# A change to a kernel

A Trainium2 kernel in Tile for eight cores. Each change is traced through the code before it is run; then its result is given, and at the end why.

## The inputs

From the reference program:

~~~python
D_MODEL = 1024
BATCH = 1
SEQ = 512
DEPTH = 2
GRID_W = 64
CTX_LEN = 256
N_MIXERS = 2
N_MLA_LAYERS = (DEPTH + 1) // 2
N_CONV_LAYERS = DEPTH // 2
MLA_HEADS = 8
QK_NOPE = 128
QK_ROPE = 64
QK_DIM = QK_NOPE + QK_ROPE
V_DIM = 128
Q_LORA = 384
KV_LORA = 256
ROPE_FREQS = QK_ROPE // 4
ROPE_THETA = 10000.0
ATTN_SCALE = QK_DIM ** -0.5
Q_BLOCK = 128
CONV_WIDTH = 3
N_EXPERTS = 16
EC_CAPACITY = 2
D_EXPERT = 1024
EPS = 1e-6
ADA_INIT = 0.5
kernel_name = "hybrid_mla_shortconv_ecmoe_dit"
_drawn_inputs = setup_float32
def setup_float32(seed: int = 0) -> dict:
    key = jax.random.key(0)
    ks = jax.random.split(key, 24)
    def nrm(k, shape, scale):
        return jax.random.normal(k, shape, jnp.float32) * scale
    return {
        "x": nrm(ks[0], (BATCH, SEQ, D_MODEL), 1.0),
        "c": nrm(ks[1], (BATCH, D_MODEL), 1.0),
        "ctx": nrm(ks[2], (BATCH, CTX_LEN, D_MODEL), 1.0),
        "c_ctx": nrm(ks[3], (D_MODEL,), 1.0),
        "norm_mix": 1.0 + nrm(ks[4], (DEPTH, D_MODEL), 0.1),
        "norm_ffn": 1.0 + nrm(ks[5], (DEPTH, D_MODEL), 0.1),
        "ada_w": nrm(ks[6], (DEPTH, D_MODEL, 6 * D_MODEL), ADA_INIT * D_MODEL ** -0.5),
        "ada_b": nrm(ks[7], (DEPTH, 6 * D_MODEL), 0.01),
        "mla_w_in": nrm(ks[8], (N_MLA_LAYERS, D_MODEL, Q_LORA + KV_LORA + QK_ROPE), D_MODEL ** -0.5),
        "mla_q_norm": 1.0 + nrm(ks[9], (N_MLA_LAYERS, Q_LORA), 0.1),
        "mla_w_qb": nrm(ks[10], (N_MLA_LAYERS, Q_LORA, MLA_HEADS * QK_DIM), Q_LORA ** -0.5),
        "mla_kv_norm": 1.0 + nrm(ks[11], (N_MLA_LAYERS, KV_LORA), 0.1),
        "mla_w_kvb": nrm(ks[12], (N_MLA_LAYERS, KV_LORA, MLA_HEADS * (QK_NOPE + V_DIM)), KV_LORA ** -0.5),
        "mla_q_gain": 1.0 + nrm(ks[13], (N_MLA_LAYERS, QK_DIM), 0.1),
        "mla_k_gain": 1.0 + nrm(ks[14], (N_MLA_LAYERS, QK_DIM), 0.1),
        "mla_w_out": nrm(ks[15], (N_MLA_LAYERS, MLA_HEADS * V_DIM, D_MODEL), (MLA_HEADS * V_DIM) ** -0.5),
        "conv_w_in": nrm(ks[16], (N_CONV_LAYERS, D_MODEL, 3 * D_MODEL), D_MODEL ** -0.5),
        "conv_w": nrm(ks[17], (N_CONV_LAYERS, CONV_WIDTH, D_MODEL), CONV_WIDTH ** -0.5),
        "conv_w_out": nrm(ks[18], (N_CONV_LAYERS, D_MODEL, D_MODEL), D_MODEL ** -0.5),
        "router_w": nrm(ks[19], (DEPTH, D_MODEL, N_EXPERTS), D_MODEL ** -0.5),
        "exp_w_gate": nrm(ks[20], (DEPTH, N_EXPERTS, D_MODEL, D_EXPERT), D_MODEL ** -0.5),
        "exp_w_up": nrm(ks[21], (DEPTH, N_EXPERTS, D_MODEL, D_EXPERT), D_MODEL ** -0.5),
        "exp_w_down": nrm(ks[22], (DEPTH, N_EXPERTS, D_EXPERT, D_MODEL), D_EXPERT ** -0.5),
    }
def setup_float32(seed=0):
    import zlib
    import numpy as np
    out = dict(_drawn_inputs(seed))
    spreads = {}
    factors = {'ctx': 4.267,
     'ada_b': 3.113,
     'mla_q_norm': 8.0,
     'mla_kv_norm': 5.673,
     'mla_q_gain': 8.0,
     'mla_k_gain': 8.0,
     'norm_ffn': 4.217}
    for name, (base, spread) in spreads.items():
        noise = np.random.default_rng([zlib.crc32(name.encode()), seed]).standard_normal(out[name].shape)
        drawn = base * np.exp(spread * noise) if base else spread * noise
        out[name] = __import__('jax').numpy.asarray(drawn.astype(out[name].dtype))
    for name, factor in factors.items():
        out[name] = (out[name] * factor).astype(out[name].dtype)
    return out
def setup_inputs():
    return {k: jnp.asarray(v).astype(jnp.bfloat16) for k, v in setup_float32(0).items()}
~~~

## The kernel

This version passes the check below. Parts that the changes do not touch are left out, as marked.

~~~python
import math
from contextlib import ExitStack
import numpy as np
from concourse import mybir
import concourse.bass as bass
import concourse.tile as tile
from concourse.masks import make_identity
BF = mybir.dt.bfloat16
HF = mybir.dt.float16
F32 = mybir.dt.float32
I32 = mybir.dt.int32
ACT = mybir.ActivationFunctionType
ALU = mybir.AluOpType
AXX = mybir.AxisListType.X
RG = [list(range(8))]
EPS = 1e-6
W8 = ("core_a", "core_b", "hbm")
def input_shard_spec():
    return {
# ... lines 20 to 24 left out
        "mla_w_qb": (None, None, W8),
        "mla_w_kvb": (None, None, W8),
# ... lines 27 to 50 left out
def kernel(tc, ins, outs):
    nc = tc.nc
    es = ExitStack()
    with es:
        const = es.enter_context(tc.sbuf_pool(name="const", bufs=1))
        wp = es.enter_context(tc.sbuf_pool(name="wp", bufs=7))
        pp = es.enter_context(tc.sbuf_pool(name="pp", bufs=1))
        ps1 = es.enter_context(tc.psum_pool(name="ps1", bufs=4))
        ps2 = es.enter_context(tc.psum_pool(name="ps2", bufs=2))
        _body(tc, nc, ins, outs, const, wp, pp, ps1, ps2)
def _body(tc, nc, ins, outs, const, wp, pp, ps1, ps2):
    V, S, T, PL, SY = nc.vector, nc.scalar, nc.tensor, nc.gpsimd, nc.sync
    out = outs[0]
    pid = SY.partition_id()
    phase = ExitStack()
    sb = phase.enter_context(tc.sbuf_pool(name="sbA", bufs=1))
    tmp = phase.enter_context(tc.sbuf_pool(name="tmpA", bufs=2))
    chain = []
    def wdma(dst, src, depth=4):
        i = SY.dma_start(dst, src)
        if len(chain) >= depth:
            tc.add_manual_dep(i.ins, chain[-depth].ins.name,
                              mybir.DependencyInfo(mybir.DependencyClass.Sync, mybir.DependencyReason.DATA),
                              reason="pace")
        chain.append(i)
        return i
    def b1(name):
        return ps1.tile([128, 512], F32, name=name, tag="b1")
    def bcast(ap, n):
        sh = list(ap.shape)
        return ap.unsqueeze(len(sh)).to_broadcast(sh + [n])
    cc = const.tile([2, 128], BF, name="cc")
    SY.dma_start(cc[0:1, :], ins["c"][:, :])
    SY.dma_start(cc[1:2, :], ins["c_ctx"][:].unsqueeze(0))
# ... lines 85 to 93 stand in the diff
    S.dma_start(vecs[112:128, :], ins["norm_ffn"][:, :].rearrange("l (c p) -> (l c) p", p=128))
    vec2 = const.tile([16, 128], BF, name="vec2")
    PL.memset(vec2[:], 0.0)
    S.dma_start(vec2[0:3, :], ins["mla_q_norm"][:, :].rearrange("l (c p) -> (l c) p", p=128))
    S.dma_start(vec2[3:5, :], ins["mla_kv_norm"][:, :].rearrange("l (c p) -> (l c) p", p=128))
    S.dma_start(vec2[5:6, :], ins["mla_q_gain"][0:1, 0:128])
    S.dma_start(vec2[6:7, 0:64], ins["mla_q_gain"][0:1, 128:192])
# ... lines 101 to 109 stand in the diff
    cosq = const.tile([64, 512], F32, name="cosq")
    sinq = const.tile([64, 512], F32, name="sinq")
    S.dma_start(cosq[:], rope_d[0:64, :])
    S.dma_start(sinq[:], rope_d[64:128, :])
    cosk = const.tile([64, 64], F32, name="cosk")
    sink = const.tile([64, 64], F32, name="sink")
    SY.dma_start(cosk[:], rope_d[0:64, bass.ds(pid * 64, 64)])
    SY.dma_start(sink[:], rope_d[64:128, bass.ds(pid * 64, 64)])
    rotf = const.tile([64, 64], F32, name="rotf")
# ... lines 119 to 163 stand in the diff
    m0s = sb.tile([128, 32], F32, name="m0s")
    V.tensor_reduce(m0s[:], mps[:, 0:64].rearrange("p (f h) -> p f h", h=2), axis=AXX, op=ALU.add)
    m0r = sb.tile([128, 8, 32], F32, name="m0r")
    def exchange(dst, src, pat, kind, **sizes):
        with tc.collective(replica_groups=RG, shared_outs=[dst], sems=1) as cx:
            (recv,) = cx.sems
            inc = cx.remote_dma_broadcast_einops(dst, src, remote_sem=recv, sizes=sizes or None, **{kind: pat})
            cx.wait_inc(recv, inc, acquire=[dst])
    exchange(m0r[:], m0s[:], "R p f -> S p R f", "repeat")
    vTp = ps1.tile([128, 128], BF, name="vTp", tag="b1")
    T.transpose(vTp[:], vecs[:], ident[:])
    vT = const.tile([128, 128], F32, name="vT")
    V.tensor_copy(vT[:], vTp[:])
    v2p = ps1.tile([128, 16], BF, name="v2p", tag="b1")
    T.transpose(v2p[:], vec2[:], ident[0:16, 0:16])
    v2 = const.tile([128, 16], F32, name="v2")
    V.tensor_copy(v2[:], v2p[:])
    V.tensor_scalar(v2[:, 9:12], v2[:, 9:12], 1.0 / 16, None, op0=ALU.mult)
    gqk = const.tile([128, 1], F32, name="gqk")
    V.tensor_mul(gqk[:], v2[:, 5:6], v2[:, 7:8])
    xp = ps1.tile([128, 8, 96], BF, name="xp", tag="b1")
    for k in range(8):
        T.transpose(xp[:, k, :], xt[:, k * 128:(k + 1) * 128], ident[0:96, 0:96])
    xT = pp.tile([128, 8, 64], F32, name="xT")
    V.tensor_copy(xT[:], xp[:, :, 0:64])
    sqx = sb.tile([128, 8, 96], BF, name="sqx", tag="ta")
    S.activation(sqx[:], xp[:], ACT.Square)
    ssx = b1("ssx")
    for k in range(8):
        T.matmul(ssx[:, 0:96], onesb[:], sqx[:, k, :], start=(k == 0), stop=(k == 7))
    rx = sb.tile([128, 96], F32, name="rx")
    rsqrt(rx[:], ssx[:, 0:96], 1024)
    xr = sb.tile([128, 8, 96], F32, name="xr", tag="t3")
    V.tensor_mul(xr[:], xp[:], rx[:].unsqueeze(1).to_broadcast([128, 8, 96]))
    M0 = sb.tile([128, 16, 2], F32, name="M0")
    V.tensor_reduce(M0[:].rearrange("p j s -> p (j s)"), m0r[:].rearrange("p r f -> p f r"), axis=AXX, op=ALU.add)
    V.tensor_add(M0[:], M0[:], bcast(vT[:, 0:16], 2))
    A0 = sb.tile([128, 8, 2], F32, name="A0")
    V.scalar_tensor_tensor(A0[:], M0[:, 8:16, :], 1.0, bcast(vT[:, 96:104], 2), op0=ALU.add, op1=ALU.mult)
    hxT = sb.tile([128, 8, 96], HF, name="hxT", tag="tb")
    hxL = sb.tile([128, 8, 96], HF, name="hxL", tag="tc")
    for s, (a, b) in enumerate(((0, 64), (64, 96))):
        V.tensor_mul(xr[:, :, a:b], xr[:, :, a:b], bcast(A0[:, :, s], b - a))
        V.tensor_add(xr[:, :, a:b], xr[:, :, a:b], bcast(M0[:, 0:8, s], b - a))
    S.copy(hxT[:], xr[:])
    V.tensor_sub(hxL[:], xr[:], hxT[:])
    kvp = b1("kvp")
    kvv = kvp[:, 0:288].rearrange("p (l t) -> p l t", t=96)
# ... lines 212 to 237 stand in the diff
        V.scalar_tensor_tensor(lkf[:, l, :], kvv[:, l, :], v2[:, 3 + l:4 + l], rkv[:], op0=ALU.mult, op1=ALU.mult)
    S.copy(lkv[:, 0:2, :], lkf[:])
    V.tensor_sub(lkv[:, 3:5, :], lkf[:], lkv[:, 0:2, :])
    sph = sb.tile([128, 96], BF, name="sph", tag="sph")
    V.tensor_copy(sph[64:128, :], ssl[64:128, 96:192])
    V.tensor_copy(lkv[64:96, 2, :].bitcast(BF), sph[64:96, :])
    V.tensor_sub(lkv[96:128, 2, :].bitcast(BF), ssl[96:128, 96:192], sph[96:128, :])
    kg = sb.tile([64, 96], HF, name="kg", tag="kg")
    V.tensor_scalar(kg[:], kvv[0:64, 2, :], v2[0:64, 8:9], None, op0=ALU.mult)
    kgr = b1("kgr")
    T.matmul(kgr[0:64, 0:64], rot[:], kg[:, 0:64], start=True, stop=True)
    t1 = sb.tile([64, 64], F32, name="t1", tag="t1")
    t2 = sb.tile([64, 64], F32, name="t2", tag="t2x")
    V.tensor_mul(t1[:], kg[:, 0:64], cosk[:])
# ... lines 252 to 257 stand in the diff
        V.scalar_tensor_tensor(lqf[:, l, :], qlv[:, l, :], v2[:, l:l + 1], rql[:], op0=ALU.mult, op1=ALU.mult)
# ... lines 259 to 267 stand in the diff
    adaC = wp.tile([128, 6144], BF, name="adaC", tag="big")
    for k in range(6):
        wdma(adaC[:, k * 1024:(k + 1) * 1024], ins["ada_w"][1, :, k * 1024:(k + 1) * 1024])
    mp1 = b1("mp1")
    for j in range(32):
        T.matmul(mp1[:, 2 * j:2 * j + 2], adaB[:, j * 128:(j + 1) * 128], sc[:, 0, :], start=True, stop=True)
    for j in range(48):
# ... lines 275 to 313 stand in the diff
    def load_expert(l, e):
        r = {}
        for nm in ("gate", "up", "down"):
            r[nm] = wp.tile([128, 8, 1024], BF, name=f"w{nm}{l}{e}", tag="big")
        for nm in ("gate", "up", "down"):
            for k in range(8):
                wdma(r[nm][:, k, :], ins["exp_w_" + nm][l, e, k * 128:(k + 1) * 128, :])
        return r
    qnp = b1("qnp")
    for j in range(6):
        T.matmul(qnp[:], wq[:, j % 3, 0:128], LQ[:, j].rearrange("p r t -> p (r t)"), start=(j == 0), stop=(j == 5))
    qrp = b1("qrp")
    for j in range(6):
        T.matmul(qrp[0:64, :], wq[:, j % 3, 128:192], LQ[:, j].rearrange("p r t -> p (r t)"), start=(j == 0), stop=(j == 5))
    kp = ps2.tile([128, 2, 512], F32, name="kp", tag="b2")
    LKf = LKV[:].rearrange("p l r t -> p l (r t)")
    for h in range(2):
        for j, l in enumerate((0, 1, 3, 4)):
            T.matmul(kp[:, h, 0:384], wkv[:, j % 2, 0:128], LKf[:, l, h * 384:(h + 1) * 384], start=(j == 0), stop=(j == 3))
    vp = ps2.tile([128, 2, 512], F32, name="vp", tag="b2")
    for kt in range(6):
        for l in range(2):
            T.matmul(vp[:, kt // 3, (kt % 3) * 128:(kt % 3 + 1) * 128], LKf[:, l, kt * 128:(kt + 1) * 128], wkv[:, l, 128:256],
                     start=(l == 0), stop=(l == 1))
    Vt = sb.tile([128, 6, 128], HF, name="Vt")
    S.copy(Vt[:].rearrange("p (a b) v -> p a (b v)", a=2), vp[:, :, 0:384])
    sqk = sb.tile([128, 2, 384], F32, name="sqk", tag="t4")
    S.activation(sqk[:], kp[:, :, 0:384], ACT.Square)
    ssk = ps2.tile([128, 2, 512], F32, name="ssk", tag="b2")
    for h in range(2):
        T.matmul(ssk[:, h, 0:384], onesf[:], sqk[:, h, :], start=True, stop=False)
        T.matmul(ssk[:, h, 0:384], o64[64:128, :], LKf[64:128, 2, h * 384:(h + 1) * 384].bitcast(BF), start=False, stop=True)
    rk = sb.tile([128, 2, 384], F32, name="rk")
    rsqrt(rk[:], ssk[:, :, 0:384], 192)
    kf = sb.tile([128, 2, 384], F32, name="kf", tag="t3")
    V.scalar_tensor_tensor(kf[:], kp[:, :, 0:384], gqk[:], rk[:], op0=ALU.mult, op1=ALU.mult)
    kT = sb.tile([128, 2, 384], HF, name="kT", tag="ta")
    S.copy(kT[:], kf[:])
# ... lines 352 to 355 left out
    kr = sb.tile([128, 2, 384], HF, name="kr")
    V.tensor_copy(kr[0:64], krf[:])
    V.tensor_copy(kr[64:128], kr[0:64])
    krL = sb.tile([64, 2, 384], HF, name="krL", tag="tc")
    V.tensor_sub(krL[:], krf[:], kr[0:64])
    qT = sb.tile([128, 512], HF, name="qT")
    V.tensor_copy(qT[:], qnp[:])
    qL = sb.tile([128, 512], HF, name="qL")
    V.tensor_sub(qL[:], qnp[:], qT[:])
    sqn = sb.tile([128, 512], F32, name="sqn", tag="t2")
    S.activation(sqn[:], qnp[:], ACT.Square)
    sqr = sb.tile([64, 512], F32, name="sqr")
    S.activation(sqr[:], qrp[0:64, :], ACT.Square)
    qg = sb.tile([64, 512], HF, name="qg")
    V.tensor_scalar(qg[:], qrp[0:64, :], v2[0:64, 6:7], None, op0=ALU.mult)
    qgr = b1("qgr")
    T.matmul(qgr[0:64, :], rot[:], qg[:], start=True, stop=True)
    ssq = b1("ssq")
    for i in range(4):
        T.matmul(ssq[:, i:i + 1], sqn[:, i * 128:(i + 1) * 128], onesf[:, 0:1], start=True, stop=False)
        T.matmul(ssq[:, i:i + 1], sqr[:, i * 128:(i + 1) * 128], onesf[0:64, 0:1], start=False, stop=True)
    rq = sb.tile([128, 4], F32, name="rq")
    rsqrt(rq[:], ssq[:, 0:4], 192)
    V.tensor_scalar(rq[:], rq[:], 192.0 ** -0.5, None, op0=ALU.mult)
    u1 = sb.tile([64, 512], F32, name="u1", tag="ua")
    u2 = sb.tile([64, 512], F32, name="u2", tag="ub")
    V.tensor_mul(u1[:], qg[:], cosq[:])
    V.tensor_mul(u2[:], qgr[0:64, :], sinq[:])
    V.tensor_add(u1[:], u1[:], u2[:])
# ... lines 385 to 390 stand in the diff
        for h in range(2):
            T.matmul(sp[:, h, 0:384], qT[:, i * 128:(i + 1) * 128], kT[:, h, :], start=True, stop=False)
            T.matmul(sp[:, h, 0:384], qT[:, i * 128:(i + 1) * 128], kL[:, h, :], start=False, stop=False)
            T.matmul(sp[:, h, 0:384], qL[:, i * 128:(i + 1) * 128], kT[:, h, :], start=False, stop=False)
            T.matmul(sp[:, h, 0:384], qr[:, i * 128:(i + 1) * 128], kr[:, h, :], start=False, stop=False)
            T.matmul(sp[:, h, 0:384], qr[0:64, i * 128:(i + 1) * 128], krL[:, h, :], start=False, stop=True)
        mx = tmp.tile([128, 1], F32, name="mx", tag="mx")
        V.tensor_reduce(mx[:], sp[:, :, 0:384], axis=mybir.AxisListType.XY, op=ALU.max)
        nm = tmp.tile([128, 1], F32, name="nm", tag="nm")
        V.scalar_tensor_tensor(nm[:], mx[:], -1.0, rq[:, i:i + 1], op0=ALU.mult, op1=ALU.mult)
        pb = tmp.tile([128, 2, 384], HF, name="pb", tag="pb")
        sm = tmp.tile([128, 1], F32, name="sm", tag="sm")
        S.activation(pb[:], sp[:, :, 0:384], ACT.Exp, bias=nm[:], scale=rq[:, i:i + 1], accum_out=sm[:])
        rs = tmp.tile([128, 1], F32, name="rs", tag="rs")
        V.reciprocal(rs[:], sm[:])
        pn = tmp.tile([128, 768], HF, name="pn", tag="pn")
        V.tensor_scalar(pn[:], pb[:].rearrange("p h k -> p (h k)"), rs[:], None, op0=ALU.mult)
        ptp = ps1.tile([128, 6, 128], HF, name="ptp", tag="b1")
        for kt in range(6):
            T.transpose(ptp[:, kt, :], pn[:, kt * 128:(kt + 1) * 128], identh[:])
        pT = tmp.tile([128, 6, 128], HF, name="pT", tag="pT")
        if i % 2 == 0:
            S.copy(pT[:], ptp[:])
        else:
            V.tensor_copy(pT[:], ptp[:])
        op = ps1.tile([128, 128], F32, name="op", tag="b1")
        for kt in range(6):
            T.matmul(op[:], Vt[:, kt, :], pT[:, kt, :], start=(kt == 0), stop=(kt == 5))
        V.tensor_copy(OT[:, 2 * i:2 * i + 2, :].rearrange("p a t -> p (a t)"), op[:])
    OR = pp.tile([128, 8, 64], HF, name="OR")
    exchange(OR[:], OT[:], "R p S t -> S p R t", "rearrange")
    phase.close()
    phase = ExitStack()
    sb = phase.enter_context(tc.sbuf_pool(name="sbB", bufs=1, reuse_waits="tile"))
    tmp = phase.enter_context(tc.sbuf_pool(name="tmpB", bufs=2, reuse_waits="tile"))
    def project_residual(rhs, w, g, resid, name):
        yp = b1(name + "p")
        ypv = yp[:].rearrange("p (c t) -> p c t", t=64)
        for c in range(8):
            for k in range(8):
                T.matmul(ypv[:, c, :], w[:, k, c * 128:(c + 1) * 128], rhs[:, k, :], start=(k == 0), stop=(k == 7))
        return add_residual(ypv, g, resid, name)
    def add_residual(ypv, g, resid, name):
        t = tmp.tile([128, 8, 64], F32, name=name + "t", tag="rt")
        V.tensor_mul(t[:], ypv, bcast(g, 64))
        xo = pp.tile([128, 8, 64], F32, name=name)
        V.tensor_add(xo[:], t[:], resid[:])
        return xo
    def row_rsqrt(xx, name):
        sq = tmp.tile([128, 8, 64], BF, name=name + "sq", tag="nsq")
        S.activation(sq[:], xx[:], ACT.Square)
        sp_ = b1(name + "ss")
        for c in range(8):
            T.matmul(sp_[:, 0:64], onesb[:], sq[:, c, :], start=(c == 0), stop=(c == 7))
        r = tmp.tile([128, 64], F32, name=name + "r", tag="nr")
        rsqrt(r[:], sp_[:, 0:64], 1024)
        return r
    x1 = project_residual(OR, wo, gm[0], xT, "x1")
    def moe(l, x1, W):
        n = f"L{l}"
        r = row_rsqrt(x1, n)
        u = sb.tile([128, 8, 64], HF, name="u" + n, tag="u")
        uf = tmp.tile([128, 8, 64], F32, name="uf", tag="rt")
        V.tensor_mul(uf[:], x1[:], r[:].unsqueeze(1).to_broadcast([128, 8, 64]))
# ... lines 455 to 460 stand in the diff
        for c in range(8):
            T.matmul(lg[0:64, 16:32], uL[:, c, :], WrA[l][:, c, 0, :], start=False, stop=(c == 7))
        ls = tmp.tile([64, 16], F32, name="ls", tag="ls")
        V.tensor_add(ls[:], lg[0:64, 0:16], rb[l][:])
        V.tensor_add(ls[:], lg[0:64, 16:32], ls[:])
        lm = tmp.tile([64, 1], F32, name="lm", tag="lm")
        V.tensor_reduce(lm[:], ls[:], axis=AXX, op=ALU.max, negate=True)
        lsum = tmp.tile([64, 1], F32, name="lsum", tag="lsum")
        S.activation(ls[:], ls[:], ACT.Exp, bias=lm[:], accum_out=lsum[:])
        V.reciprocal(lsum[:], lsum[:])
        V.tensor_scalar(ls[:], ls[:], lsum[:], None, op0=ALU.mult)
        T.transpose(lg[0:16, 64:128], ls[:], identf[0:64, 0:64])
# ... lines 473 to 510 stand in the diff
        for kk in range(2):
            gp = b1(n + f"gp{kk}")
            for k4 in range(4):
                k = kk * 4 + k4
# ... lines 515 to 528 stand in the diff
                V.tensor_scalar(ohg[:, q, e, :], iota[:], rank[:, e, q:q + 1], kc[:, q, e:e + 1], op0=ALU.is_equal, op1=ALU.mult)
        otp = ps1.tile([128, 4, 128], HF, name=n + "otp", tag="b1")
        for q in range(4):
            T.transpose(otp[:, q, :], ohg[:, q].rearrange("p e s -> p (e s)"), identh[:])
        ohT = sb.tile([128, 8, 4, 16], HF, name="ohT" + n, tag="ohT")
        V.tensor_copy(ohT[:], otp[:].rearrange("s q (r p) -> s r q p", p=16))
        hT = []
        for e in range(2):
            gps, ups = b1(n + f"g{e}"), b1(n + f"u{e}")
            h_ = sb.tile([128, 8, 64], HF, name=f"hT{e}" + n, tag=f"hT{e}")
            sg = tmp.tile([128, 8, 64], F32, name="sg", tag="sg")
            for pt, wt in ((gps, W[e]["gate"]), (ups, W[e]["up"])):
                for f in range(8):
                    for k in range(8):
                        T.matmul(pt[:, f * 64:(f + 1) * 64], wt[:, k, f * 128:(f + 1) * 128], xs[:, k, e * 64:(e + 1) * 64],
                                 start=(k == 0), stop=(k == 7))
            for hf in range(2):
                S.activation(sg[:, hf * 4:(hf + 1) * 4, :].rearrange("p f t -> p (f t)"), gps[:, hf * 256:(hf + 1) * 256], ACT.Silu)
# ... lines 547 to 575 stand in the diff
    for j in range(3):
        wdma(cwi[:, :, j, :], ins["conv_w_in"][0, :, bass.ds(pid * 128 + j * 1024, 128)].rearrange("(k p) f -> p k f", p=128))
    cwo = wp.tile([128, 8, 1024], BF, name="cwo", tag="big")
    for k in range(8):
        wdma(cwo[:, k, :], ins["conv_w_out"][0, k * 128:(k + 1) * 128, :])
    W1 = [load_expert(1, 0), load_expert(1, 1)]
    r = row_rsqrt(x2, "cv")
    t = tmp.tile([128, 8, 64], F32, name="cvt", tag="rt")
    V.tensor_mul(t[:], x2[:], r[:].unsqueeze(1).to_broadcast([128, 8, 64]))
# ... lines 585 to 591 stand in the diff
    for j in range(3):
        pj = b1(f"cv{j}")
        for k in range(8):
            T.matmul(pj[:], cwi[:, k, j, :], HXv[:, k], start=(k == 0), stop=(k == 7))
        bcv.append(pj)
    bs = sb.tile([128, 512], F32, name="bs", tag="xs")
    S.copy(bs[:], bcv[0][:])
    cs = sb.tile([128, 512], F32, name="cs")
    S.copy(cs[:], bcv[1][:])
    uu = sb.tile([128, 514], F32, name="uu")
    V.memset(uu[:, 0:1], 0.0)
    V.memset(uu[:, 513:514], 0.0)
    V.tensor_mul(uu[:, 1:513], bcv[2][:], cs[:])
    yc = sb.tile([128, 512], F32, name="yc", tag="ysb")
    V.tensor_scalar(yc[:], uu[:, 0:512], v2[:, 9:10], None, op0=ALU.mult)
    V.scalar_tensor_tensor(yc[:], uu[:, 1:513], v2[:, 10:11], yc[:], op0=ALU.mult, op1=ALU.add)
    V.scalar_tensor_tensor(yc[:], uu[:, 2:514], v2[:, 11:12], yc[:], op0=ALU.mult, op1=ALU.add)
    zc = sb.tile([128, 8, 64], HF, name="zc")
    V.tensor_mul(zc[:].rearrange("p r t -> p (r t)"), yc[:], bs[:])
    zr = sb.tile([128, 8, 64], HF, name="zr")
    exchange(zr[:], zc[:], "R p S t -> S p R t", "rearrange")
    x3 = project_residual(zr, cwo, gm[1], x2, "x3")
    x4 = moe(1, x3, W1)
    xb = sb.tile([128, 8, 64], BF, name="xb")
    V.tensor_copy(xb[:], x4[:])
    fp = ps1.tile([128, 512], BF, name="fp", tag="b1")
    for c in range(8):
        h = c // 4
# ... lines 620 to 626 stand in the diff
    S.dma_start(ov[1], FO[64:128])
    phase.close()
~~~

## The check

Each version is built for the chip and then run in the instruction-level simulator with its race detector on. The run must end, and the outputs must be finite and agree with the reference within bounds. A version can fail by a data race, a semaphore race, a deadlock, NaN or inf, wrong values, a read of memory that it has not written, or a refusal by the build. The simulator fills memory that was never written with NaN and refuses most reads of bytes that still belong to an earlier tile. Tile gives a tile its slot at its first write; tiles of one tag take their slots in the order in which the code first writes them, while other ready work may be reordered; a deadlock over slots is found when the kernel is built.

## Change 1, to the kernel above

~~~diff
--- before.py
+++ after.py
@@ -85,9 +85,47 @@
     adaA = sb.tile([128, 2048], BF, name="adaA", tag="t4")
     wdma(adaA[:, 0:1024], ins["ada_w"][0, :, 0:1024])
     wdma(adaA[:, 1024:2048], ins["ada_w"][0, :, 1024:2048])
+    S.preload_act_table_set("silu_and_others")
     xt = sb.tile([96, 1024], BF, name="xt", tag="t2")
     S.dma_start(xt[0:64, :], ins["x"][0])
     S.dma_start(xt[64:96, :], ins["ctx"][0])
+    w_in = wp.tile([128, 8, 704], BF, name="w_in", tag="big")
+    for k in range(0, 8, 2):
+        wdma(w_in[:, k:k + 2, :], ins["mla_w_in"][0, k * 128:(k + 2) * 128, :].rearrange("(k p) f -> p k f", p=128))
+    wq = const.tile([128, 3, 192], BF, name="wq")
+    wdma(wq[:], ins["mla_w_qb"][0].rearrange("(k p) f -> p k f", p=128))
+    wkv = const.tile([128, 2, 256], BF, name="wkv")
+    wdma(wkv[:], ins["mla_w_kvb"][0].rearrange("(k p) f -> p k f", p=128))
+    identf = const.tile([128, 128], F32, name="identf")
+    make_identity(nc, identf[:])
+    ident = const.tile([128, 128], BF, name="ident")
+    V.tensor_copy(ident[:], identf[:])
+    identh = const.tile([128, 128], HF, name="identh")
+    V.tensor_copy(identh[:], identf[:])
+    onesb = const.tile([128, 128], BF, name="onesb")
+    PL.memset(onesb[:], 1.0)
+    onesf = const.tile([128, 128], F32, name="onesf")
+    PL.memset(onesf[:], 1.0)
+    o64 = const.tile([128, 128], BF, name="o64")
+    PL.memset(o64[:], 1.0 / 32)
+    epsT = const.tile([128, 1], F32, name="epsT")
+    PL.memset(epsT[:], EPS)
+    iota = const.tile([128, 64], HF, name="iota")
+    PL.iota(iota[:], pattern=[[1, 64]], base=0, channel_multiplier=0, allow_small_or_imprecise_dtypes=True)
+    esel = const.tile([2, 2, 128], F32, name="esel")
+    V.tensor_copy(esel[:, 0, :], identf[0:2, 0:1].to_broadcast([2, 128]))
+    V.tensor_copy(esel[:, 1, :], identf[0:2, 1:2].to_broadcast([2, 128]))
+    def rsqrt(dst, src, n, np_=128):
+        S.activation(dst, src, ACT.Ln, bias=epsT[0:np_], scale=1.0 / n)
+        S.activation(dst, dst, ACT.Exp, scale=-0.5)
+    scp = ps1.tile([128, 2], BF, name="scp", tag="b1")
+    T.transpose(scp[:], cc[:], ident[0:2, 0:2])
+    scf = const.tile([128, 2], F32, name="scf")
+    S.activation(scf[:], scp[:], ACT.Silu)
+    sc = const.tile([128, 2, 2], HF, name="sc")
+    V.tensor_copy(sc[:, :, 0], scf[:])
+    V.tensor_sub(sc[:, :, 1], scf[:], sc[:, :, 0])
+    S.preload_act_table_set("natural_log_exp_and_others")
     vecs = const.tile([128, 128], BF, name="vecs")
     S.dma_start(vecs[0:96, :], ins["ada_b"][:, :].rearrange("l (c p) -> (l c) p", p=128))
     S.dma_start(vecs[96:112, :], ins["norm_mix"][:, :].rearrange("l (c p) -> (l c) p", p=128))
@@ -101,9 +139,6 @@
     S.dma_start(vec2[7:8, :], ins["mla_k_gain"][0:1, 0:128])
     S.dma_start(vec2[8:9, 0:64], ins["mla_k_gain"][0:1, 128:192])
     S.dma_start(vec2[9:12, :], ins["conv_w"][0])
-    w_in = wp.tile([128, 8, 704], BF, name="w_in", tag="big")
-    for k in range(0, 8, 2):
-        wdma(w_in[:, k:k + 2, :], ins["mla_w_in"][0, k * 128:(k + 2) * 128, :].rearrange("(k p) f -> p k f", p=128))
     rope_d = nc.inline_tensor(_rope_tables(), name="rope_tab")
     rot_d = nc.inline_tensor(_rot_matrix(), name="rope_rot")
     idx_d = nc.inline_tensor(np.tile((511 - np.arange(512, dtype=np.int32))[None], (16, 1)), name="tok_idx")
@@ -119,45 +154,11 @@
     S.dma_start(rotf[:], rot_d[:, :])
     idxt = const.tile([16, 64], I32, name="idxt")
     SY.dma_start(idxt[:], idx_d[:, bass.ds(pid * 64, 64)])
-    wq = const.tile([128, 3, 192], BF, name="wq")
-    wdma(wq[:], ins["mla_w_qb"][0].rearrange("(k p) f -> p k f", p=128))
-    wkv = const.tile([128, 2, 256], BF, name="wkv")
-    wdma(wkv[:], ins["mla_w_kvb"][0].rearrange("(k p) f -> p k f", p=128))
     wr = const.tile([128, 2, 8, 16], BF, name="wr")
     for l in range(2):
         S.dma_start(wr[:, l], ins["router_w"][l].rearrange("(k p) e -> p k e", p=128))
-    identf = const.tile([128, 128], F32, name="identf")
-    make_identity(nc, identf[:])
-    ident = const.tile([128, 128], BF, name="ident")
-    V.tensor_copy(ident[:], identf[:])
-    identh = const.tile([128, 128], HF, name="identh")
-    V.tensor_copy(identh[:], identf[:])
-    onesb = const.tile([128, 128], BF, name="onesb")
-    PL.memset(onesb[:], 1.0)
-    onesf = const.tile([128, 128], F32, name="onesf")
-    PL.memset(onesf[:], 1.0)
-    o64 = const.tile([128, 128], BF, name="o64")
-    PL.memset(o64[:], 1.0 / 32)
-    epsT = const.tile([128, 1], F32, name="epsT")
-    PL.memset(epsT[:], EPS)
     rot = const.tile([64, 64], HF, name="rot")
     V.tensor_copy(rot[:], rotf[:])
-    iota = const.tile([128, 64], F32, name="iota")
-    PL.iota(iota[:], pattern=[[1, 64]], base=0, channel_multiplier=0, allow_small_or_imprecise_dtypes=True)
-    esel = const.tile([2, 2, 128], F32, name="esel")
-    V.tensor_copy(esel[:, 0, :], identf[0:2, 0:1].to_broadcast([2, 128]))
-    V.tensor_copy(esel[:, 1, :], identf[0:2, 1:2].to_broadcast([2, 128]))
-    def rsqrt(dst, src, n, np_=128):
-        S.activation(dst, src, ACT.Ln, bias=epsT[0:np_], scale=1.0 / n)
-        S.activation(dst, dst, ACT.Exp, scale=-0.5)
-    scp = ps1.tile([128, 2], BF, name="scp", tag="b1")
-    T.transpose(scp[:], cc[:], ident[0:2, 0:2])
-    scf = const.tile([128, 2], F32, name="scf")
-    S.activation(scf[:], scp[:], ACT.Silu)
-    sc = const.tile([128, 2, 2], HF, name="sc")
-    V.tensor_copy(sc[:, :, 0], scf[:])
-    V.tensor_sub(sc[:, :, 1], scf[:], sc[:, :, 0])
-    S.preload_act_table_set("natural_log_exp_and_others")
     mps = b1("mps")
     for j in range(16):
         T.matmul(mps[:, 4 * j:4 * j + 4], adaA[:, j * 128:(j + 1) * 128], sc[:].rearrange("p s h -> p (s h)"), start=True, stop=True)
@@ -212,26 +213,15 @@
     for l, (o, np_) in enumerate(((384, 128), (512, 128), (640, 64))):
         for k in range(16):
             T.matmul(kvv[0:np_, l, :], w_in[:, k % 8, o:o + np_], (hxT if k < 8 else hxL)[:, k % 8, :], start=(k == 0), stop=(k == 15))
-    qlp = b1("qlp")
-    qlv = qlp[:, 0:192].rearrange("p (l t) -> p l t", t=64)
-    for l in range(3):
-        for k in range(16):
-            T.matmul(qlv[:, l, :], w_in[:, k % 8, l * 128:(l + 1) * 128], (hxT if k < 8 else hxL)[:, k % 8, 0:64], start=(k == 0), stop=(k == 15))
     sqkv = sb.tile([128, 3, 96], F32, name="sqkv", tag="ua")
     S.activation(sqkv[:, 0:2, :], kvv[:, 0:2, :], ACT.Square)
     S.activation(sqkv[0:64, 2, :], kvv[0:64, 2, :], ACT.Square)
-    sqq = sb.tile([128, 3, 64], BF, name="sqq", tag="sqq")
-    S.activation(sqq[:], qlv[:], ACT.Square)
     ssl = b1("ssl")
     for l in range(2):
         T.matmul(ssl[:, 0:96], onesf[:], sqkv[:, l, :], start=(l == 0), stop=(l == 1))
     T.matmul(ssl[:, 96:192], onesf[0:64, :], sqkv[0:64, 2, :], start=True, stop=True)
-    for l in range(3):
-        T.matmul(ssl[:, 192:256], onesb[:], sqq[:, l, :], start=(l == 0), stop=(l == 2))
     rkv = sb.tile([128, 96], F32, name="rkv", tag="rkv")
     rsqrt(rkv[:], ssl[:, 0:96], 256)
-    rql = sb.tile([128, 64], F32, name="rql", tag="rql")
-    rsqrt(rql[:], ssl[:, 192:256], 384)
     lkv = sb.tile([128, 5, 96], HF, name="lkv")
     lkf = sb.tile([128, 2, 96], F32, name="lkf", tag="ub")
     for l in range(2):
@@ -252,6 +242,17 @@
     V.tensor_mul(t2[:], kgr[0:64, 0:64], sink[:])
     V.tensor_add(lkv[0:64, 2, 0:64], t1[:], t2[:])
     V.tensor_copy(lkv[0:64, 2, 64:96], kg[:, 64:96])
+    qlp = b1("qlp")
+    qlv = qlp[:, 0:192].rearrange("p (l t) -> p l t", t=64)
+    for l in range(3):
+        for k in range(16):
+            T.matmul(qlv[:, l, :], w_in[:, k % 8, l * 128:(l + 1) * 128], (hxT if k < 8 else hxL)[:, k % 8, 0:64], start=(k == 0), stop=(k == 15))
+    sqq = sb.tile([128, 3, 64], BF, name="sqq", tag="sqq")
+    S.activation(sqq[:], qlv[:], ACT.Square)
+    for l in range(3):
+        T.matmul(ssl[:, 192:256], onesb[:], sqq[:, l, :], start=(l == 0), stop=(l == 2))
+    rql = sb.tile([128, 64], F32, name="rql", tag="rql")
+    rsqrt(rql[:], ssl[:, 192:256], 384)
     lq = sb.tile([128, 6, 64], HF, name="lq")
     lqf = sb.tile([128, 3, 64], F32, name="lqf", tag="lqf")
     for l in range(3):
@@ -259,9 +260,12 @@
     S.copy(lq[:, 0:3, :], lqf[:])
     V.tensor_sub(lq[:, 3:6, :], lqf[:], lq[:, 0:3, :])
     LKV = sb.tile([128, 5, 8, 96], HF, name="LKV")
-    exchange(LKV[:], lkv[:], "R p l t -> S p l R t", "repeat")
     LQ = sb.tile([128, 6, 8, 64], HF, name="LQ")
-    exchange(LQ[:], lq[:], "R p l t -> S p l R t", "repeat")
+    with tc.collective(replica_groups=RG, shared_outs=[LKV[:], LQ[:]], sems=2) as cx:
+        i0 = cx.remote_dma_broadcast_einops(LKV[:], lkv[:], remote_sem=cx.sems[0], repeat="R p l t -> S p l R t")
+        i1 = cx.remote_dma_broadcast_einops(LQ[:], lq[:], remote_sem=cx.sems[1], repeat="R p l t -> S p l R t")
+        cx.wait_inc(cx.sems[0], i0, acquire=[LKV[:]])
+        cx.wait_inc(cx.sems[1], i1, acquire=[LQ[:]])
     adaB = wp.tile([128, 4096], BF, name="adaB", tag="big")
     for k in range(4):
         wdma(adaB[:, k * 1024:(k + 1) * 1024], ins["ada_w"][0, :, 2048 + k * 1024:3072 + k * 1024])
@@ -275,39 +279,6 @@
         T.matmul(mp1[:, 64 + 2 * j:66 + 2 * j], adaC[:, j * 128:(j + 1) * 128], sc[:, 0, :], start=True, stop=True)
     m1s = sb.tile([128, 80], F32, name="m1s")
     V.tensor_reduce(m1s[:], mp1[:, 0:160].rearrange("p (f h) -> p f h", h=2), axis=AXX, op=ALU.add)
-    m1r = sb.tile([128, 8, 80], F32, name="m1r")
-    exchange(m1r[:], m1s[:], "R p f -> S p R f", "repeat")
-    M1 = pp.tile([128, 80], F32, name="M1")
-    V.tensor_reduce(M1[:], m1r[:].rearrange("p r f -> p f r"), axis=AXX, op=ALU.add)
-    V.tensor_add(M1[:], M1[:], vT[:, 16:96])
-    Af = [pp.tile([128, 8], F32, name=f"Af{l}") for l in range(2)]
-    Ac = pp.tile([128, 8], F32, name="Ac")
-    WrA = [pp.tile([128, 8, 2, 16], HF, name=f"WrA{l}") for l in range(2)]
-    for l, o in enumerate((16, 64)):
-        V.scalar_tensor_tensor(Af[l][:], M1[:, o:o + 8], 1.0, vT[:, 112 + 8 * l:120 + 8 * l], op0=ALU.add, op1=ALU.mult)
-        wrf = sb.tile([128, 8, 16], F32, name=f"wrf{l}", tag="wrf")
-        V.tensor_mul(wrf[:], wr[:, l], bcast(Af[l][:], 16))
-        V.tensor_copy(WrA[l][:, :, 0, :], wrf[:])
-        V.tensor_sub(WrA[l][:, :, 1, :], wrf[:], WrA[l][:, :, 0, :])
-    V.scalar_tensor_tensor(Ac[:], M1[:, 40:48], 1.0, vT[:, 104:112], op0=ALU.add, op1=ALU.mult)
-    Bf = [M1[:, 8:16], M1[:, 56:64]]
-    Bc = M1[:, 32:40]
-    rb = []
-    for l in range(2):
-        bb = tmp.tile([128, 8, 64], HF, name=f"bb{l}", tag="bb")
-        V.tensor_copy(bb[:], bcast(Bf[l], 64))
-        rbp = b1(f"rbp{l}")
-        for c in range(8):
-            T.matmul(rbp[0:64, 0:16], bb[:, c, :], wr[:, l, c, :], start=(c == 0), stop=(c == 7))
-        rbl = pp.tile([64, 16], F32, name=f"rb{l}")
-        V.tensor_copy(rbl[:], rbp[0:64, 0:16])
-        rb.append(rbl)
-        gs = pp.tile([128, 3, 8], F32, name="gs")
-    V.tensor_scalar(gs[:, 0], M1[:, 24:32], 64.0, None, op0=ALU.mult)
-    V.tensor_scalar(gs[:, 1], M1[:, 72:80], 64.0, None, op0=ALU.mult)
-    V.tensor_scalar(gs[:, 2], M1[:, 48:56], 16.0, None, op0=ALU.mult)
-    gm = [M1[:, 0:8], gs[:, 2]]
-    gf = [gs[:, 0], gs[:, 1]]
     wo = wp.tile([128, 8, 1024], BF, name="wo", tag="big")
     for k in range(8):
         wdma(wo[:, k, :], ins["mla_w_out"][0, k * 128:(k + 1) * 128, :])
@@ -385,6 +356,39 @@
     qr = sb.tile([128, 512], HF, name="qr")
     V.tensor_copy(qr[0:64, :], u1[:])
     V.tensor_sub(qr[64:128, :], u1[:], qr[0:64, :])
+    m1r = sb.tile([128, 8, 80], F32, name="m1r")
+    exchange(m1r[:], m1s[:], "R p f -> S p R f", "repeat")
+    M1 = pp.tile([128, 80], F32, name="M1")
+    V.tensor_reduce(M1[:], m1r[:].rearrange("p r f -> p f r"), axis=AXX, op=ALU.add)
+    V.tensor_add(M1[:], M1[:], vT[:, 16:96])
+    Af = [pp.tile([128, 8], F32, name=f"Af{l}") for l in range(2)]
+    Ac = pp.tile([128, 8], F32, name="Ac")
+    WrA = [pp.tile([128, 8, 2, 16], HF, name=f"WrA{l}") for l in range(2)]
+    for l, o in enumerate((16, 64)):
+        V.scalar_tensor_tensor(Af[l][:], M1[:, o:o + 8], 1.0, vT[:, 112 + 8 * l:120 + 8 * l], op0=ALU.add, op1=ALU.mult)
+        wrf = sb.tile([128, 8, 16], F32, name=f"wrf{l}", tag="wrf")
+        V.tensor_mul(wrf[:], wr[:, l], bcast(Af[l][:], 16))
+        V.tensor_copy(WrA[l][:, :, 0, :], wrf[:])
+        V.tensor_sub(WrA[l][:, :, 1, :], wrf[:], WrA[l][:, :, 0, :])
+    V.scalar_tensor_tensor(Ac[:], M1[:, 40:48], 1.0, vT[:, 104:112], op0=ALU.add, op1=ALU.mult)
+    Bf = [M1[:, 8:16], M1[:, 56:64]]
+    Bc = M1[:, 32:40]
+    rb = []
+    for l in range(2):
+        bb = tmp.tile([128, 8, 64], HF, name=f"bb{l}", tag="bb")
+        V.tensor_copy(bb[:], bcast(Bf[l], 64))
+        rbp = b1(f"rbp{l}")
+        for c in range(8):
+            T.matmul(rbp[0:64, 0:16], bb[:, c, :], wr[:, l, c, :], start=(c == 0), stop=(c == 7))
+        rbl = pp.tile([64, 16], F32, name=f"rb{l}")
+        V.tensor_copy(rbl[:], rbp[0:64, 0:16])
+        rb.append(rbl)
+        gs = pp.tile([128, 3, 8], F32, name="gs")
+    V.tensor_scalar(gs[:, 0], M1[:, 24:32], 64.0, None, op0=ALU.mult)
+    V.tensor_scalar(gs[:, 1], M1[:, 72:80], 64.0, None, op0=ALU.mult)
+    V.tensor_scalar(gs[:, 2], M1[:, 48:56], 16.0, None, op0=ALU.mult)
+    gm = [M1[:, 0:8], gs[:, 2]]
+    gf = [gs[:, 0], gs[:, 1]]
     OT = sb.tile([128, 8, 64], HF, name="OT")
     for i in range(4):
         sp = ps2.tile([128, 2, 512], F32, name="sp", tag="b2")
@@ -455,6 +459,9 @@
         S.copy(u[:], uf[:])
         uL = sb.tile([128, 8, 64], HF, name="uL" + n, tag="uL")
         V.tensor_sub(uL[:], uf[:], u[:])
+        hm = sb.tile([128, 8, 64], HF, name="hm" + n, tag="hm")
+        PL.tensor_mul(uf[:], uf[:], bcast(Af[l][:], 64))
+        PL.tensor_add(hm[:], uf[:], bcast(Bf[l], 64))
         lg = b1(n + "lg")
         for c in range(8):
             T.matmul(lg[0:64, 0:32], u[:, c, :], WrA[l][:, c].rearrange("p h e -> p (h e)"), start=(c == 0), stop=False)
@@ -473,38 +480,45 @@
         key = sb.tile([16, 64], I32, name="key" + n, tag="key")
         V.scalar_tensor_tensor(key[:], lg[0:16, 64:128].bitcast(I32), -512, idxt[:], op0=ALU.bitwise_and, op1=ALU.bitwise_or)
         KR = sb.tile([2, 4, 8, 16], F32, name="KR" + n, tag="KR")
-        exchange(KR[:], key[:].bitcast(F32), "R (S e) (q p) -> S e q R p", "rearrange", e=2, p=16)
+        S.preload_act_table_set("silu_and_others")
         up = ps1.tile([128, 512], HF, name=n + "up", tag="b1")
         for c in range(8):
             h = c // 4
-            T.transpose(up[h * 64:(h + 1) * 64, (c % 4) * 128:(c % 4 + 1) * 128], u[:, c, :], identh[:])
+            T.transpose(up[h * 64:(h + 1) * 64, (c % 4) * 128:(c % 4 + 1) * 128], hm[:, c, :], identh[:])
         U = sb.tile([128, 512], HF, name="U" + n, tag="U")
         V.tensor_copy(U[:], up[:])
         H = sb.tile([128, 4, 1024], HF, name="H" + n, tag="H")
-        with tc.collective(replica_groups=RG, shared_outs=[H[:]], sems=1) as cx:
-            (recv,) = cx.sems
-            inc = 0
+        with tc.collective(replica_groups=RG, shared_outs=[KR[:], H[:]], sems=2) as cx:
+            i0 = cx.remote_dma_broadcast_einops(KR[:], key[:].bitcast(F32), remote_sem=cx.sems[0],
+                                                rearrange="R (S e) (q p) -> S e q R p", sizes={"e": 2, "p": 16})
+            i1 = 0
             for h in range(2):
-                inc += cx.remote_dma_broadcast_einops(H[:, :, h * 512:(h + 1) * 512], U[h * 64:(h + 1) * 64, :], remote_sem=recv,
-                                                      repeat="R (q p) f -> S (R p) q f", sizes={"p": 16, "q": 4})
-            cx.wait_inc(recv, inc, acquire=[H[:]])
+                i1 += cx.remote_dma_broadcast_einops(H[:, :, h * 512:(h + 1) * 512], U[h * 64:(h + 1) * 64, :], remote_sem=cx.sems[1],
+                                                     repeat="R (q p) f -> S (R p) q f", sizes={"p": 16, "q": 4})
+            cx.wait_inc(cx.sems[0], i0, acquire=[KR[:]])
+            cx.wait_inc(cx.sems[1], i1, acquire=[H[:]])
         kcp = b1(n + "kcp")
         for q in range(4):
             T.transpose(kcp[:, 2 * q:2 * q + 2], KR[:, q].rearrange("e r p -> e (r p)"), identf[0:2, 0:2])
         kc = sb.tile([128, 4, 2], F32, name="kc" + n, tag="kc")
         V.tensor_copy(kc[:].rearrange("p q e -> p (q e)"), kcp[:, 0:8])
         rank = sb.tile([128, 2, 4], F32, name="rank" + n, tag="rank")
-        lb = []
+        nk = sb.tile([128, 4], F32, name="nk" + n, tag="nk")
+        V.tensor_scalar(nk[:, 0:4], kcp[:, 1:8:2], -1.0, None, op0=ALU.mult)
+        oh = sb.tile([128, 4, 2, 64], HF, name="oh" + n, tag="oh")
         for e in range(2):
             lbp = b1(n + f"lb{e}")
             T.matmul(lbp[:], esel[:, e, :], KR[:].rearrange("e q r p -> e (q r p)"), start=True, stop=True)
-            lb.append(lbp)
             for q in range(4):
-                jk = tmp.tile([128, 512], BF, name="jk", tag="jk")
-                V.tensor_scalar(jk[:], lbp[:], kc[:, q, e:e + 1], None, op0=ALU.is_gt, op1=ALU.add,
-                                accum_out=rank[:, e, q:q + 1])
-        oh = sb.tile([128, 4, 2, 64], HF, name="oh" + n, tag="oh")
-        for e in range(2):
+                if e == 0 or q == 0:
+                    jk = tmp.tile([128, 512], BF, name="jk", tag="jk")
+                    V.tensor_scalar(jk[:], lbp[:], kc[:, q, e:e + 1], None, op0=ALU.is_gt, op1=ALU.add,
+                                    accum_out=rank[:, e, q:q + 1])
+                else:
+                    js = tmp.tile([128, 512], BF, name="js", tag="js")
+                    S.activation(js[:], lbp[:], ACT.Sign, bias=nk[:, q:q + 1], accum_out=rank[:, e, q:q + 1])
+            if e == 1:
+                V.tensor_scalar(rank[:, 1, 1:4], rank[:, 1, 1:4], 0.5, 255.5, op0=ALU.mult, op1=ALU.add)
             for q in range(4):
                 V.tensor_scalar(oh[:, q, e, :], iota[:], rank[:, e, q:q + 1], None, op0=ALU.is_equal)
         xs = sb.tile([128, 8, 128], HF, name="xs" + n, tag="xs")
@@ -515,14 +529,11 @@
                 for q in range(4):
                     T.matmul(gp[:, k4 * 128:(k4 + 1) * 128], H[:, q, k * 128:(k + 1) * 128], oh[:, q].rearrange("p e s -> p (e s)"),
                              start=(q == 0), stop=(q == 3))
-            for k4 in range(4):
-                k = kk * 4 + k4
-                if k4 % 2 == 0:
-                    V.tensor_scalar(xs[:, k, :], gp[:, k4 * 128:(k4 + 1) * 128], Af[l][:, k:k + 1], Bf[l][:, k:k + 1],
-                                    op0=ALU.mult, op1=ALU.add)
-                else:
-                    S.activation(xs[:, k, :], gp[:, k4 * 128:(k4 + 1) * 128], ACT.Identity, bias=Bf[l][:, k:k + 1],
-                                 scale=Af[l][:, k:k + 1])
+            dst = xs[:, kk * 4:(kk + 1) * 4, :].rearrange("p k s -> p (k s)")
+            if kk == 0:
+                V.tensor_copy(dst, gp[:])
+            else:
+                S.copy(dst, gp[:])
         ohg = sb.tile([128, 4, 2, 64], HF, name="ohg" + n, tag="ohg")
         for e in range(2):
             for q in range(4):
@@ -547,29 +558,41 @@
                 V.scalar_tensor_tensor(h_[:, hf * 4:(hf + 1) * 4, :].rearrange("p f t -> p (f t)"), ups[:, hf * 256:(hf + 1) * 256],
                                        1.0 / 64, sg[:, hf * 4:(hf + 1) * 4, :].rearrange("p f t -> p (f t)"), op0=ALU.mult, op1=ALU.mult)
             hT.append(h_)
-        yp = ps2.tile([128, 2, 512], F32, name=n + "yp", tag="b2")
+        S.preload_act_table_set("natural_log_exp_and_others")
+        ysb = sb.tile([128, 1024], HF, name="ysb" + n, tag="ysb")
+        ZS = [sb.tile([128, 8, 4, 64], HF, name=f"ZS{hh}" + n, tag=f"ZS{hh}") for hh in range(2)]
+        ZR = [sb.tile([128, 8, 256], HF, name=f"ZR{hh}" + n, tag=f"ZR{hh}") for hh in range(2)]
         for nn in range(2):
+            yp = b1(n + f"yp{nn}")
             for f in range(8):
                 for e in range(2):
-                    T.matmul(yp[e * 64:(e + 1) * 64, nn, :], hT[e][:, f, :], W[e]["down"][:, f, nn * 512:(nn + 1) * 512],
+                    T.matmul(yp[e * 64:(e + 1) * 64, :], hT[e][:, f, :], W[e]["down"][:, f, nn * 512:(nn + 1) * 512],
                              start=(f == 0), stop=(f == 7))
-        ysb = sb.tile([128, 1024], HF, name="ysb" + n, tag="ysb")
-        V.tensor_copy(ysb[:, 0:512], yp[:, 0, :])
-        S.copy(ysb[:, 512:1024], yp[:, 1, :])
-        ZS = sb.tile([128, 8, 8, 64], HF, name="ZS" + n, tag="ZS")
-        for c in range(8):
-            zp = b1(n + "zp")
-            T.matmul(zp[:], ysb[:, c * 128:(c + 1) * 128], ohT[:].rearrange("s r q p -> s (r q p)"), start=True, stop=True)
-            if c % 2 == 0:
-                V.tensor_copy(ZS[:, :, c, :], zp[:].rearrange("p (r t) -> p r t", t=64))
-            else:
-                S.copy(ZS[:, :, c, :], zp[:].rearrange("p (r t) -> p r t", t=64))
-        ZR = sb.tile([128, 8, 512], HF, name="ZR" + n, tag="ZR")
-        exchange(ZR[:], ZS[:].rearrange("p s c t -> p s (c t)"), "R p S f -> S p R f", "rearrange")
-        zs = b1(n + "zs")
-        for rr in range(8):
-            T.matmul(zs[:], identh[:], ZR[:, rr, :], start=(rr == 0), stop=(rr == 7))
-        return add_residual(zs[:].rearrange("p (c t) -> p c t", t=64), gf[l], x1, "x2" + n)
+            V.tensor_copy(ysb[:, nn * 512:nn * 512 + 256], yp[:, 0:256])
+            S.copy(ysb[:, nn * 512 + 256:(nn + 1) * 512], yp[:, 256:512])
+        for nn in range(2):
+            for c4 in range(4):
+                c = nn * 4 + c4
+                zp = b1(n + "zp")
+                T.matmul(zp[:], ysb[:, c * 128:(c + 1) * 128], ohT[:].rearrange("s r q p -> s (r q p)"), start=True, stop=True)
+                src = zp[:].rearrange("p (r t) -> p r t", t=64)
+                if c % 2 == 0:
+                    V.tensor_scalar(ZS[nn][:, :, c4, :], src, gf[l][:, c:c + 1], None, op0=ALU.mult)
+                else:
+                    S.activation(ZS[nn][:, :, c4, :], src, ACT.Identity, scale=gf[l][:, c:c + 1])
+        with tc.collective(replica_groups=RG, shared_outs=[ZR[0][:], ZR[1][:]], sems=2) as cx:
+            iz = [cx.remote_dma_broadcast_einops(ZR[hh][:], ZS[hh][:].rearrange("p s c t -> p s (c t)"), remote_sem=cx.sems[hh],
+                                                 rearrange="R p S f -> S p R f") for hh in range(2)]
+            for hh in range(2):
+                cx.wait_inc(cx.sems[hh], iz[hh], acquire=[ZR[hh][:]])
+        xo = pp.tile([128, 8, 64], F32, name="x2" + n)
+        for hh in range(2):
+            zs = b1(n + f"zs{hh}")
+            for rr in range(8):
+                T.matmul(zs[:, 0:256], identh[:], ZR[hh][:, rr, :], start=(rr == 0), stop=(rr == 7))
+            V.tensor_add(xo[:, hh * 4:(hh + 1) * 4, :].rearrange("p c t -> p (c t)"), zs[:, 0:256],
+                         x1[:, hh * 4:(hh + 1) * 4, :].rearrange("p c t -> p (c t)"))
+        return xo
     W0 = [load_expert(0, 0), load_expert(0, 1)]
     x2 = moe(0, x1, W0)
     cwi = sb.tile([128, 8, 3, 128], BF, name="cwi")
@@ -585,7 +608,7 @@
     V.tensor_mul(t[:], t[:], bcast(Ac[:], 64))
     hc = sb.tile([128, 8, 64], HF, name="hc")
     V.tensor_add(hc[:], t[:], bcast(Bc, 64))
-    HX = sb.tile([128, 8, 512], HF, name="HX", tag="ZR")
+    HX = sb.tile([128, 8, 512], HF, name="HX")
     exchange(HX[:], hc[:].rearrange("p c t -> p (c t)"), "R p f -> S p R f", "repeat")
     HXv = HX[:].rearrange("p r (c t) -> p c r t", t=64)
     bcv = []
@@ -620,7 +643,7 @@
         T.transpose(fp[h * 64:(h + 1) * 64, (c % 4) * 128:(c % 4 + 1) * 128], xb[:, c, :], ident[:])
     fo = sb.tile([128, 512], BF, name="fo")
     V.tensor_copy(fo[:], fp[:])
-    FO = sb.tile([128, 8, 512], BF, name="FO", tag="ZS")
+    FO = sb.tile([128, 8, 512], BF, name="FO", tag="H")
     exchange(FO[:], fo[:], "R p f -> S p R f", "repeat")
     ov = out[0].rearrange("(r t) (h f) -> h t r f", t=64, h=2)
     SY.dma_start(ov[0], FO[0:64])
~~~

### Trace

**Step 1. The diff in order.**
- Head: `preload_act_table_set("silu_and_others")` is added; `w_in`, `wq`, `wkv`, identities, ones, `epsT`, `esel`, `rsqrt`, `scp`/`sc` move up; `iota` goes from F32 to HF.
- `qlp`, `sqq`, `rql` move behind the `kg` rotation; PSUM tag `b1` order changes.
- LKV and LQ exchanges become one collective with two semaphores.
- The `m1r` exchange, `M1`, `Af`, `WrA`, `rb`, `gs` move behind `qr`.
- `moe`: new `hm` on PL; KR and H in one collective; new `nk`, `js`; ranks through `ACT.Sign`; `xs` becomes a plain copy.
- `moe` tail: `yp` moves from `b2` to `b1`; ZS and ZR are split in two; `gf` is applied before the exchange; `xo` is written in halves.
- `HX` loses tag `ZR`; `FO` takes tag `H`.

**Step 2. Moved head.** `scp` is written by `T.transpose(scp[:], cc[:], ident[0:2, 0:2])`. `cc` is loaded above, and `ident` is copied from `identf` above it. `rsqrt` needs `epsT`, memset just above. `rot` stays behind `rotf`. The wdma order is still adaA ×2, w_in ×4, wq, wkv, so the pacing chain is the same. `iota` holds 0..63, exact in fp16, and is compared with an F32 pointer scalar; VectorE converts both to fp32.

**Step 3. `qlp` and the shared `ssl` bank.** First writes of `b1` are now kvp, ssl, kgr, qlp: four slots. Does kgr's slot wait on something behind it? Its predecessors (v2p, xp, ssx) have readers finished before `hxT`, so no cycle forms. `ssl[:, 192:256]` opens with `start=(l == 0)` after groups 0:96 and 96:192 have stopped. The Trainium skill's PSUM page says first_mm clears bits, not data, so the earlier columns keep their sums. `rql` is written before `lqf` reads it.

**Step 4. The two-semaphore collectives.** LKV increments `sems[0]` and is awaited with `i0`; LQ uses `sems[1]` and `i1`. Each wait has a semaphore of its own, so one transfer's increments cannot fill the other's count. In `moe`, `i1` sums h=0 and h=1, both writing H, and the wait takes the sum. KR's pattern and sizes are those of the removed exchange. All cores run the same collective order, and the sources `key` and `U` precede the block.

**Step 5. Moved `m1r` block.** `m1s` is written before it. The first uses of `M1`, `gm`, `rb`, `Af` and `Bc` come after the attention loop, in `project_residual` and `moe`. `rbp0` and `rbp1` follow `ssq` in `b1` and are released by `V.tensor_copy(rbl[:], ...)`. Nothing reads early.

**Step 6. `hm`.** `PL.tensor_mul(uf[:], uf[:], bcast(Af[l][:], 64))` runs on GpSimd with SBUF operands, so no PSUM operand is involved. `uf` is still read by `uL` before the overwrite, a hazard that Tile tracks. `hm = uf*Af + Bf` is transposed and gathered; the old code gathered `u` and applied Af and Bf afterwards. A one-hot gather commutes with the per-feature affine where a slot holds exactly one token; ranks 0..63 fill all 64 slots, so the values agree.

**Step 7. Ranks by Sign.** `kcp` columns are 2q+e, so `kcp[:, 1:8:2]` picks e=1 for q=0..3, and `nk[:, q] = -kc[:, q, 1]`. For e=1, q=1: Sign(lb − k) sums to gt − lt. Keys carry distinct low nine bits, so gt + lt = 511 and gt = 0.5·sum + 255.5, which is the code's constant. q=0 of e=1 still goes through `is_gt`, and `rank[:, 1, 1:4]` alone is rescaled. e=0 has all four on VectorE. Two engines read `lbp` in one bank; Tile serialises them.

**Step 8. Tail of `moe`.** `yp` groups e=0 and e=1 lie on partitions 0–63 and 64–127, different quadrants, so each first_mm clears only its own bits. V reads 0:256 and S reads 256:512 of one bank, serialised by Tile. `zp`, c=0: nn=0, c4=0 on V; c=5: nn=1, c4=1 on S; c=7: c4=3. ZS[hh] is [128,8,4,64], its rearranged 256 columns match ZR[hh]. `xo` covers c 0..3 and 4..7. `gf` is per feature and constant over experts, so scaling before the sum is equivalent.

**Step 9. SBUF space.** The growth is not small: HX 8192 of its own, hm 1024, js 2×1024, nk 32. ZS0+ZS1 and ZR0+ZR1 are each 8192, what ZS and ZR took. Does phase B still fit? The tiles are printed, so it can be added, in bytes per partition, each tile rounded up to 32:
- `wp`: 7 × 16384 = 114688.
- `const`: cc, vecs, vec2 768; cosq, sinq 4096; cosk, sink, rotf, idxt 1024; wq 1152; wkv 1024; wr 512; identf, ident, identh 1024; onesb, onesf, o64 1024; epsT 32; rot 128; iota 128; esel 1024; scf, sc 64; vT 512; v2 64; gqk 32. Sum 12608.
- `pp`: xT 2048, M1 320, Af and Ac 96, WrA 1024, rb 128, gs 96, OR 1024, x1, x2L0, x3, x2L1 8192. Sum 12928.
- `sbB`: u, uL, hm 3072; key 256; KR 2048; U 1024; H 8192; kc, rank, nk 96; oh 1024; xs 2048; ohg, ohT 2048; hT0, hT1 2048; ysb 2048; ZS0, ZS1 8192; ZR0, ZR1 8192; cwi 6144; hc 1024; HX 8192; cs 2048; uu 2080; zc, zr, xb, fo 4096. Sum 63872.
- `tmpB`, two each: rt 2048, nsq 1024, nr 256, ls 64, lm 32, lsum 32, jk 1024, js 1024, sg 2048 = 7552, doubled 15104.

The total is 114688 + 12608 + 12928 + 63872 + 15104 = 219200. The Trainium skill's SBUF page gives 224 KiB active less 16 KiB of descriptor scratch, about 208 KiB = 212992. The excess is 6208.

**Step 10. The same sum for the version before.** Remove 8192 + 1024 + 32 + 2048 and add 128 for the F32 iota: 208032, which is 4960 under 212992. This agrees with the version that passes. Hidden lines could only add tiles. `phase.close()` has already released sbA and tmpA, so they give nothing further back. `FO` on `H` is 8192 in an 8192 slot and costs nothing; `HX` alone is larger than the old margin.

**Step 11. Weighing.** The arithmetic, PSUM groups, semaphores and slot order close. The one place that does not is phase B's footprint: 219200 bytes against about 212992, independent of any schedule and met while pools are placed. The remaining doubt is how exactly the builder counts its limit: a limit at the full 224 KiB would admit it. The forecast is a refusal by the build for lack of SBUF space, led by the untagged `HX`.

Verdict before the run: the build refuses it (chance of passing: 32 in 100).

### Result

The version was refused by the build.

~~~text
ValueError: Not enough space for pool "tmpB" with 14.75 kb per partition, max_allocated=0 in MemoryType.SB. There was 8.53125 kb per partition left
Pool allocated at kernel.py:471
~~~

## Trying a fix

Steps 9 to 11 found it: `tmpB`'s 15104 bytes are the message's 14.75 kb; 8.53125 kb (8736 bytes) remained. The shortfall is 6368, against 6208 predicted. Untagged `HX` set it off. Tag `H` supplies 8192 bytes, its gathers finished before `HX` arrives.

~~~diff
--- before.py
+++ after.py
@@ -609,5 +609,5 @@
     hc = sb.tile([128, 8, 64], HF, name="hc")
     V.tensor_add(hc[:], t[:], bcast(Bc, 64))
-    HX = sb.tile([128, 8, 512], HF, name="HX")
+    HX = sb.tile([128, 8, 512], HF, name="HX", tag="H")
     exchange(HX[:], hc[:].rearrange("p c t -> p (c t)"), "R p f -> S p R f", "repeat")
     HXv = HX[:].rearrange("p r (c t) -> p c r t", t=64)
~~~

`HX` costs nothing in the 8192-byte `H` slot, so `tmpB` fits with 1824 bytes to spare. The slot is used by the first `H`, `HX`, the second `H` and `FO`, with disjoint lifetimes in that order, so no cycle of slot waits should form. The risk is a fault that the refusal hid, in the merged collectives, the `ACT.Sign` ranks or the moved tables. The arithmetic is firm, which outweighs that. Chance of passing: 84 in 100.

The patched version passed the check.

The run confirms that the build now accepts the version and that the outputs pass; the patched version was not run on a chip. The patch cures the fault: the pools really shrink. It gives up only the slot that the change had given `HX` for itself. The order of the shared slot is one that the data already imposes: `HX` is computed from the result of the first `moe`, and the second `H` from `HX`. No other printed tile needs the same mend.

## Why change 1 failed

Every pool must fit in what the pools placed before it leave; the message shows this rule, and the code's pools show that tiles of one tag share that tag's `bufs` slots, one slot in `sbB`. Before the change, `HX` was protected by tag `ZR`, whose tile had its size. The change splits that tile into `ZR0` and `ZR1` of 4096 bytes each, so neither holds `HX` without growing, and it leaves `HX` untagged.

On a chip. The build refuses this version, so no program exists and nothing reaches a chip.

The trace in hindsight. The forecast of a refusal was right, and step 9 decided it by adding every pool in bytes. One figure there misses: "The excess is 6208" should be 6368. The four other pools recount to 204096, and the message leaves 8736, so 212832 bytes were available, 160 under the trace's limit of 212992. Nothing printed explains the 160. By the same count, the old margin in step 10 is about 4800 rather than 4960, still less than `HX` alone.

Step 5 has one slip: it places the first use of `Bc` in `project_residual` or `moe`, while the code first reads it between the two `moe` calls, in `V.tensor_add(hc[:], t[:], bcast(Bc, 64))`. That is still after the attention loop, so nothing reads early. The result settles step 11's doubt: the builder's limit lies near 208 KiB, not at 224 KiB. The pass of the patched version bears out the overall finding of steps 2 to 8 that nothing else in the change breaks the check.

To carry over. When a change adds a tile, enlarges one or takes one off a shared tag, charge each tag the size of its largest tile, and an untagged tile its own full size. Then add every live pool per partition in bytes, with `bufs` and 32-byte rounding, against about 208 KiB, and treat a sum within a few hundred bytes of that as open.
